# A change to a kernel

A Trainium2 kernel in raw Bass. Each change is traced through the code before it is run; then its result is given, and at the end why.

## The inputs

From the reference program:

~~~python
D_MODEL = 2048
BATCH = 1
SEQ = 256
DEPTH = 1
DEC_BATCH = 8
DEC_SEQ = 4
PAST_LEN = 2048
PAGE_SIZE = 128
D_A = D_MODEL
H_A = 8
DH_A = D_A // H_A
D_B = D_MODEL
G_B = 8
CHUNK = 128
CONV_W = 4
EPS = 1e-6
COLUMN_SPLITS = (("q", D_A), ("k", D_A), ("v", D_A), ("o", D_A), ("za", D_A),
                 ("ig", H_A), ("fg", H_A),
                 ("u", D_B), ("vb", D_B), ("zb", D_B),
                 ("ga", D_MODEL), ("gb", D_MODEL))
kernel_name = "hybrid_mlstm_gmlp_gated_decode_step"
_drawn_inputs = setup_inputs
def setup_inputs(seed: int = 0) -> dict:
    key = jax.random.key(seed)
    ks = jax.random.split(key, 24)
    f32 = jnp.float32
    nrm = lambda k, s, sc: (jax.random.normal(k, s, f32) * sc)
    n_cols = _n_cols()
    return {
        "x_prompt": nrm(ks[0], (BATCH, SEQ, D_MODEL), 1.0),
        "x_sample": nrm(ks[1], (DEC_BATCH, DEC_SEQ, D_MODEL), 1.0),
        "state_mlstm_C": nrm(ks[2], (DEC_BATCH, H_A, DH_A, DH_A), DH_A ** -0.5),
        "state_mlstm_n": nrm(ks[3], (DEC_BATCH, H_A, DH_A), DH_A ** -0.5),
        "state_mlstm_m": nrm(ks[4], (DEC_BATCH, H_A), 1.0),
        "state_conv_qk": nrm(ks[5], (DEC_BATCH, CONV_W - 1, 2 * D_A), 1.0),
        "g_pre": 1.0 + nrm(ks[6], (D_MODEL,), 0.05),
        "w_in": nrm(ks[7], (D_MODEL, n_cols), D_MODEL ** -0.5),
        "b_ig": nrm(ks[8], (H_A,), 0.1),
        "b_fg": jnp.linspace(3.0, 6.0, H_A, dtype=f32) + nrm(ks[9], (H_A,), 0.1),
        "w_conv": nrm(ks[10], (CONV_W, 2 * D_A), CONV_W ** -0.5),
        "b_conv": nrm(ks[11], (2 * D_A,), 0.02),
        "g_head": 1.0 + nrm(ks[12], (H_A, DH_A), 0.05),
        "ln_g": 1.0 + nrm(ks[13], (D_B,), 0.05),
        "ln_b": nrm(ks[14], (D_B,), 0.02),
        "w_s": nrm(ks[15], (G_B, CHUNK, CHUNK), 0.5 * CHUNK ** -0.5),
        "b_s": 1.0 + nrm(ks[16], (G_B, CHUNK), 0.1),
        "w_pa": nrm(ks[17], (D_A, D_MODEL), D_A ** -0.5),
        "w_pb": nrm(ks[18], (D_B, D_MODEL), D_B ** -0.5),
        "w_out": nrm(ks[19], (D_MODEL, D_MODEL), D_MODEL ** -0.5),
        "g_post": 1.0 + nrm(ks[20], (D_MODEL,), 0.05),
    }
def setup_inputs(seed=0):
    import zlib
    import numpy as np
    out = dict(_drawn_inputs(seed))
    spreads = {}
    factors = {'g_head': 3.454, 'ln_b': 2.792}
    for name, (base, spread) in spreads.items():
        noise = np.random.default_rng([zlib.crc32(name.encode()), seed]).standard_normal(out[name].shape)
        drawn = base * np.exp(spread * noise) if base else spread * noise
        out[name] = __import__('jax').numpy.asarray(drawn.astype(out[name].dtype))
    for name, factor in factors.items():
        out[name] = (out[name] * factor).astype(out[name].dtype)
    return out
~~~

## The kernel

This version passes the check below. Parts that the changes do not touch are left out, as marked.

~~~python
import concourse.bass as bass
from concourse import mybir
F32 = mybir.dt.float32
F32R = mybir.dt.float32r
ALU = mybir.AluOpType
ACT = mybir.ActivationFunctionType
ds = bass.ds
P = 128
D = 2048
KT = D // P
HEADS, DH = 8, 256
GROUPS = 8
TP, NB, TS = 256, 8, 4
S = NB * TS
T = TP + S
PW = 256
# ... lines 17 to 20 left out
XPS = HIST + TP
XPW = XPS + NB * (HIST + TS)
CW = XPW - HIST
HALVES = (slice(0, D // 2), slice(D // 2, D))
QUARTERS = tuple(slice(c, c + D // 4) for c in range(0, D, D // 4))
Y_PARTS = ([(P, 0, slice(c, c + D // 4)) for c in (0, D // 4)] + [(P, 0, slice(D // 2, D))]
# ... lines 27 to 32 stand in the diff
COL_Q, COL_K, COL_V, COL_O, COL_ZA = (D * i for i in range(5))
COL_IG = 5 * D
COL_U = COL_IG + 2 * HEADS
COL_VB, COL_ZB, COL_GA, COL_GB = (COL_U + D * i for i in range(1, 5))
V0, G0, MB0, H0, MA0, O0 = 0, 8, 24, 40, 80, 96
V_USE, G_USE, MB_USE, H_USE, MA_USE, O_USE = (0, 0), (4, 4), (12, 12), (20, 20), (44, 36), (52, 44)
PAIRS = 104
class Steps:
    def __init__(self, eng, sem, before=0):
        self.eng, self.sem, self.before, self.n = eng, sem, before, 0
    def __call__(self, ins):
        self.n += 1
        ins.then_inc(self.sem, 1)
        self.eng.wait_ge(self.sem, self.before + self.n)
def build(nc, x_prompt, x_sample, state_C, state_n, state_m, state_conv, g_pre, w_in, b_ig, b_fg,
# ... lines 48 to 51 left out
    class Area:
        def __init__(self, start):
            self.at = start
        def __call__(self, name, shape, dt=F32):
            n = 4
            for s in shape[1:]:
                n *= s
            t = nc.alloc_sbuf_tensor_at(name, shape, dt, offset=self.at)
            self.at += (n + 31) // 32 * 32
            assert self.at <= limit, (name, self.at, limit)
            return t
    fixed = Area(base)
    xh = fixed("xh", [P, KT, T], F32R)
    xl = fixed("xl", [P, KT, T], F32R)
    raw = fixed("raw", [P, CHUNKS, CK, PW])
# ... lines 67 to 83 left out
    nT = fixed("nT", [P, 2, NB * HEADS, 2], F32R)
# ... lines 85 to 89 left out
    phase = y_.at
# ... lines 91 to 116 left out
    ypost_end = b.at
    g = Area(yarea)
# ... lines 119 to 136 left out
    gqs = g("gqs", [96, T])
    gqs4 = g("gqs4", [96, P])
    gdx = g("gdx", [P, HEADS, NB])
    gmn = g("gmn", [HEADS, 1 + NB])
# ... lines 141 to 154 stand in the diff
    kst = a("kst", [P, DH], F32R)
# ... lines 156 to 165 stand in the diff
    vz = a("vz", [P, 2, T])
    og = a("og", [P, 2, T])
    tg = og
# ... lines 169 to 174 stand in the diff
    hst = a("hst", [P, 4, S])
    bcrow = a("bcrow", [P, T + S], F32R)
    ones8h = a("ones8h", [P, P], F32R)
    r3 = a("r3", [P, 3])
    q3 = a("q3", [P, 3])
    f3 = a("f3", [P, 3])
    a = Area(after_part)
# ... lines 182 to 185 left out
    a = Area(phase)
    vf_o = a("vf_o", [P, 2, 2, T])
    assert a.at <= after_part
    a = Area(yarea)
    otok = a("otok", [P, 3, D])
    gpost = a("gpost", [P, D])
    assert a.at <= phase
    xres = Area(base)("xres", [P, 3, D])
    a = Area(phase + 2 * 2 * T * 4)
    osq = a("osq", [P, 3, 8])
    squared = a("squared", [P, 3, PW])
    nout = a("nout", [(NB + 1) * HEADS, DH])
    ps = nc.alloc_psum_tensor("ps", [P, 8, 512], F32)
    def sem(name):
        return nc.alloc_semaphore(name)
    raw_landed = [sem(f"raw_landed{c}") for c in range(CHUNKS)]
    hi_ready, lo_ready, chunk_done = sem("hi_ready"), sem("lo_ready"), sem("chunk_done")
    slot_free = [sem("slot0_free"), sem("slot1_free")]
    x_in, par_in, gin, w_sp_in, ln_in = ([sem(f"x_in{t}") for t in range(3)], sem("par_in"), sem("gin"),
                                         sem("w_sp_in"), sem("ln_in"))
    x_norm_a, x_in_rest, x_sum = sem("x_norm_a"), sem("x_in_rest"), sem("x_sum")
    ws_row, wsb_mm, wsb_set, n_step = sem("ws_row"), sem("wsb_mm"), sem("wsb_set"), sem("n_step")
    n_turn, n_rows, tt_set = sem("n_turn"), sem("n_rows"), sem("tt_set")
    gw_zero, g_in, table_in = sem("gw_zero"), sem("g_in"), sem("table_in")
    consts, const_v, par_t, par_set = sem("consts"), sem("const_v"), sem("par_t"), sem("par_set")
    x_sq, x_var, x_rstd, x_norm, x_t, x_hi, x_lo = (sem(n) for n in (
        "x_sq", "x_var", "x_rstd", "x_norm", "x_t", "x_hi", "x_lo"))
    vf_set, tok_t, tok_ev = sem("vf_set"), sem("tok_t"), sem("tok_ev")
    of_set, otok_t, otok_ev = sem("of_set"), sem("otok_t"), sem("otok_ev")
    gw_hi, gw_lo, g_mm, g_dve, g_act_in, g_act = (sem(n) for n in (
        "gw_hi", "gw_lo", "g_mm", "g_dve", "g_act_in", "g_act"))
    g_rows, g_t, g_set, ws_t, ws_set, v_var, v_rstd, m_out = (sem(n) for n in (
        "g_rows", "g_t", "g_set", "ws_t", "ws_set", "v_var", "v_rstd", "m_out"))
    gb_in, pool_step = sem("gb_in"), sem("pool_step")
    vn_step, vn_ready, sp_mm, sp_used, yg_ready, yg_hi, vr_out, yg_lo = (sem(n) for n in (
        "vn_step", "vn_ready", "sp_mm", "sp_used", "yg_ready", "yg_hi", "vr_out", "yg_lo"))
    ma_sum, ma_hi, ma_lo = sem("ma_sum"), sem("ma_hi"), sem("ma_lo")
    h_const = sem("h_const")
    hst_in, c_in = sem("hst_in"), [sem("c_in0"), sem("c_in1")]
    hist_t, hist_set, bc_row, bc_mm, w_arg, w_exp = (sem(n) for n in (
        "hist_t", "hist_set", "bc_row", "bc_mm", "w_arg", "w_exp"))
    q_ev, k_ev, v_ev, conv_step, silu_q, silu_k, qm_set = (sem(n) for n in (
        "q_ev", "k_ev", "v_ev", "conv_step", "silu_q", "silu_k", "qm_set"))
    ct_t, ct_ev, s_mm, p_set, cn_set, cn_t, cst_ev = (sem(n) for n in (
        "ct_t", "ct_ev", "s_mm", "p_set", "cn_set", "cn_t", "cst_ev"))
    kt_t, kt_ev, kvs_t, kvs_ev, vt_t, vt_ev, num_mm, den_step, r_set, sq_set, var_set, rs_set, f_set = (
        sem(n) for n in ("kt_t", "kt_ev", "kvs_t", "kvs_ev", "vt_t", "vt_ev", "num_mm", "den_step", "r_set",
                         "sq_set", "var_set", "rs_set", "f_set"))
    h_set, ht_t, z_set, gate_set, yf_set, ya_hi, cp_mm, cp_ev, nn_ev, vm_set, cs_mm, cs_ev = (
        sem(n) for n in ("h_set", "ht_t", "z_set", "gate_set", "yf_set", "ya_hi", "cp_mm", "cp_ev",
                         "nn_ev", "vm_set", "cs_mm", "cs_ev"))
# ... lines 237 to 243 stand in the diff
        "x_again", "g_post_in", "o_sq", "osq_set", "o_var", "o_rstd", "y_set", "y_out"))
    def chunked(w):
        return w.rearrange("(c k p) n -> c p k n", k=CK, p=P)
    w_in_v, w_pa_v, w_pb_v, w_out_v = (chunked(w) for w in (w_in, w_pa, w_pb, w_out))
    xp_v = x_prompt.rearrange("o (n p) d -> p (o n) d", p=P)
    xs_v = x_sample.rearrange("b t d -> (b t) d")
    Cs_in = state_C.rearrange("b h (p v) k -> p b h (v k)", p=P)
    Cs_out = C_s.rearrange("b h (p v) k -> p b h (v k)", p=P)
    Cp_out = C_p.rearrange("o h (p v) k -> p (o h) (v k)", p=P)
    conv_in_v = state_conv.rearrange("b r (s n) -> (b r) s n", s=2)
    conv_p_v = conv_p.rearrange("o r (s n) -> (o r) s n", s=2)
    conv_s_v = conv_s.rearrange("b r (s n) -> (b r) s n", s=2)
    block = nc.Block()
    block.__enter__()
# ... lines 258 to 288 stand in the diff
        with sp.Fori(0, GROUPS) as i:
            load_pair(G0 + 2 * i, w_in_v, COL_U + PW * i)
            load_pair(G0 + 1 + 2 * i, w_in_v, COL_ZB + PW * i)
        with sp.Fori(0, 8) as i:
            load_pair(MB0 + 2 * i, w_in_v, COL_GB + PW * i)
# ... lines 294 to 300 stand in the diff
        for i in range(2):
            load_pair(O0 + i, w_out_v, PW * i)
        sp.wait_ge(chunk_done, 4 * O0)
        sp.dma_start(gpost[:], g_post.partition_broadcast(P)).then_inc(g_post_in, 16)
        with sp.Fori(2, 8) as i:
            load_pair(O0 + i, w_out_v, PW * i)
        sp.dma_start(xres[:, 0:2, :], xp_v).then_inc(x_again, 16)
        sp.dma_start(xres[0:S, 2, :], xs_v).then_inc(x_again, 16)
        y_rows = (y_prompt[0, 0:P, :], y_prompt[0, P:TP, :], y_sample.rearrange("b t d -> (b t) d"))
        for k, (n, t, cols) in enumerate(Y_PARTS):
            sp.wait_ge(y_set, k + 1)
            sp.dma_start(y_rows[t][:, cols], otok[0:n, t, cols]).then_inc(y_out, 16)
        sp.wait_ge(y_out, 16 * len(Y_PARTS))
    @block.tensor
    def _(pe):
        def chunk(pair, c, slot, free, mh_, ml_, pieces=None):
            pe.wait_ge(lo_ready, 4 * pair + (c + 1))
            if c == 0 and free is not None:
                pe.wait_ge(slot_free[slot], free)
            for kk in range(CK):
                k = CK * c + kk
                if pieces is not None:
                    pieces(k)
                for j in range(2):
                    out = ps[:, 2 * slot + j, 0:T]
                    cols = slice(P * j, P * j + P)
# ... lines 327 to 331 left out
        def turn(out_bank, src, j):
            for t in range(2):
                pe.transpose(ps[:, out_bank, PW * t + P * j:PW * t + P * j + P],
# ... lines 335 to 369 left out
        def w_s_corners():
            pe.wait_ge(ws_set, 2)
            nc.tensor.matmul(ps[:, 6, 0:S], rep4[:],
                             wsT[:, :, 0:TS], start=True, stop=True).then_inc(ws_t, 1)
# ... lines 374 to 384 left out
        def turn_v(s, pair, reused=True):
            pe.wait_ge(vf_set, pair + 1)
            if reused:
                pe.wait_ge(tok_ev, pair - 1)
# ... lines 389 to 394 left out
        def v_body(i, first=False, second=False):
            for s in range(2):
                for c in range(CHUNKS):
# ... lines 398 to 403 left out
                    if c == 1 and not (first and s == 0):
# ... lines 405 to 408 left out
                        if not (first or second):
                            pe.wait_ge(g_set, 1)
# ... lines 411 to 418 left out
        v_body(0, first=True)
# ... lines 420 to 422 left out
        def g_body(i, first=False):
            for c in range(CHUNKS):
# ... lines 425 to 427 left out
                if c == (3 if first else 2):
# ... lines 429 to 433 left out
                    for j in range(2):
                        cols = slice(P * j, P * j + P)
                        for t in range(2):
                            nc.tensor.matmul(ps[:, 4 + j, P * t:P * t + P], vn[:, t, cols],
                                             wsT[:, ds(i, 1), :].squeeze(1), start=True, stop=True)
                        last = nc.tensor.matmul(ps[:, 4 + j, TP:T], vn[:, 2, cols], wd[:, ds(i, 1), :].squeeze(1),
# ... lines 440 to 443 left out
        g_body(0, first=True)
# ... lines 445 to 453 left out
        def inter(h, b):
            pe.wait_ge(ct_lo, 8 * h + b + 1)
            if b == 0:
                pe.wait_ge(qm_set, h + 1)
            for kh in range(2):
# ... lines 459 to 465 stand in the diff
            pe.wait_ge(vm_set, 8 * h + b + 1)
            if b >= 3:
                pe.wait_ge(cs_ev, 8 * h + b - 2)
            for vh in range(2):
                last = nc.tensor.matmul(ps[:, NEW_BANK[b % 3], DH * vh:DH * vh + DH],
                                        vm[:, b % 4, vh::2], kst[:], start=True, stop=True)
            last.then_inc(cs_mm, 1)
        with pe.Fori(0, HEADS) as h:
            for c in range(CHUNKS):
                chunk(H0 + 5 * h, c, 0, H_USE[0] + 3 * h, xh, xl)
                if c == 2:
                    pe.wait_ge(bc_row, h + 1)
                    pe.wait_ge(hi_ready, 4 * (H0 + 1) + 1 + 20 * h)
                    nc.tensor.matmul(ps[:, X5, 0:T + S], ones8h[:], bcrow[:], start=True, stop=True
                                     ).then_inc(bc_mm, 1)
            for c in range(CHUNKS):
                chunk(H0 + 1 + 5 * h, c, 1, H_USE[1] + 2 * h, xh, xl)
# ... lines 483 to 487 left out
            for c in range(CHUNKS):
                chunk(H0 + 2 + 5 * h, c, 0, H_USE[0] + 1 + 3 * h, xh, xl)
                if c >= 1:
                    inter(h, c - 1)
            for c in range(CHUNKS):
                chunk(H0 + 3 + 5 * h, c, 1, H_USE[1] + 1 + 2 * h, xh, xl)
# ... lines 494 to 571 left out
        def turn_o(s, pair, reused=True):
            pe.wait_ge(of_set, pair + 1)
            if reused:
                pe.wait_ge(otok_ev, pair - 1)
            turn(4 + 2 * s, vf_o[:, s], 0)
            turn(4 + 2 * s, vf_o[:, s], 1).then_inc(otok_t, 1)
        def o_body(i, first=False, second=False):
# ... lines 579 to 592 left out
        o_body(0, first=True)
# ... lines 594 to 598 left out
    def _(act):
        def split_hi(pair, c, first=False):
            act.wait_ge(raw_landed[c], 16 * pair + 16)
            if not first:
                act.wait_ge(chunk_done, 4 * pair - 3 + c)
            nc.scalar.activation(whi[:, c], raw[:, c], ACT.Copy).then_inc(hi_ready, 1)
# ... lines 605 to 621 left out
        split_hi(0, 0, first=True)
# ... lines 623 to 639 left out
        nc.scalar.activation(wg2[:, :, 0:8], wg[:, :, 0:8], ACT.Copy).then_inc(gw_hi, 1)
        nc.scalar.activation(wg2[:, :, 32:40], wg[:, :, 8:16], ACT.Copy).then_inc(gw_hi, 1)
        def v_body(i, first=False, second=False):
            for s in range(2):
                pair = V0 + s + 2 * i
# ... lines 645 to 656 left out
                nc.scalar.activation(vf[:, s], results(s), ACT.Copy).then_inc(vf_set, 1)
                act.wait_ge(vf_set, 2 * i + s + 1)
                act.sem_inc(slot_free[s], 1)
        v_body(0, first=True)
# ... lines 661 to 663 left out
        def g_body(i, first=False):
# ... lines 665 to 668 left out
            nc.scalar.activation(uf[:], results(0), ACT.Copy).then_inc(slot_free[0], 1)
# ... lines 670 to 673 left out
            nc.scalar.activation(yh[:, ds(2 * i, 2), :], yf_g[:], ACT.Copy).then_inc(yg_hi, 1)
        g_body(0, first=True)
# ... lines 676 to 685 left out
        def to_padded(j, slot, done):
            nc.scalar.activation(xp[:, j:j + 2, HIST:XPS], ps[:, 2 * slot:2 * slot + 2, 0:TP],
                                 ACT.Copy).then_inc(done, 1)
            for jj in range(2):
                last = nc.scalar.activation(
                    xp[:, j + jj, XPS:XPW].rearrange("p (b t) -> p b t", t=HIST + TS)[:, :, HIST:],
                    ps[:, 2 * slot + jj, TP:T].rearrange("p (b t) -> p b t", t=TS), ACT.Copy)
                last.then_inc(done, 1)
        def silu(j, done):
            nc.scalar.activation(qk[:, j:j + 2, 0:TP], acc[:, :, 0:TP], ACT.Silu).then_inc(done, 1)
            for jj in range(2):
                nc.scalar.activation(
                    qk[:, j + jj, TP:T].rearrange("p (b t) -> p b t", t=TS),
# ... lines 699 to 709 stand in the diff
                if c == 3:
                    act.wait_ge(w_arg, h + 1)
                    nc.scalar.activation(W[:, 0:416], W[:, 0:416], ACT.Exp).then_inc(w_exp, 1)
            act.wait_ge(h_const, 1)
# ... lines 714 to 716 left out
            for c in range(CHUNKS):
                split_hi(H0 + 2 + 5 * h, c)
                if c == 0:
                    act.wait_ge(wsb_mm, h + 1)
                    nc.scalar.activation(wsb, ps[:, 4, 0:T], ACT.Copy).then_inc(wsb_set, 1)
# ... lines 722 to 727 left out
            for c in range(CHUNKS):
                split_hi(H0 + 3 + 5 * h, c)
# ... lines 730 to 733 left out
            nc.scalar.activation(vz[:], results(0), ACT.Copy).then_inc(v_ev, 1)
            act.wait_ge(v_ev, h + 1)
            act.sem_inc(slot_free[0], 1)
            for c in range(CHUNKS):
                split_hi(H0 + 4 + 5 * h, c)
# ... lines 739 to 745 left out
                if c == 3:
# ... lines 747 to 751 left out
                    nc.scalar.activation(vtok_h[0:S, 2, 0:DH], ps[0:S, 5, DH:2 * DH],
                                         ACT.Copy).then_inc(kvs_ev, 1)
            act.wait_ge(nn_ev, h + 1)
            nc.scalar.activation(og[:], results(1), ACT.Tanh, scale=0.5).then_inc(slot_free[1], 1)
            for c in range(CHUNKS):
                split_hi(H0 + 5 + 5 * h, c)
                if c == 0:
                    act.wait_ge(vt_t, h + 1)
                    nc.scalar.activation(vtok_h[:, 0:2, 0:DH], ps[:, 5, :].rearrange("p (t v) -> p t v", t=2),
                                         ACT.Copy).then_inc(vt_ev, 1)
                    act.wait_ge(inter_mm, 8 * h + 8)
                    nc.scalar.activation(vtok_h[S:2 * S, 2, :], ps[S:2 * S, 4, 0:DH + 2],
                                         ACT.Copy).then_inc(lo_rows, 1)
# ... lines 765 to 781 left out
            nc.scalar.activation(yh[:, ds(2 * h, 2), :], yf[:], ACT.Copy).then_inc(ya_hi, 1)
            act.wait_ge(cp_mm, h + 1)
            nc.scalar.activation(cpo[:], ps[:, 5, :].rearrange("p (v k) -> p v k", v=2),
                                 ACT.Copy).then_inc(cp_ev, 1)
            act.wait_ge(cp_ev, h + 1)
        with act.Fori(0, 8) as i:
# ... lines 788 to 795 left out
            nc.scalar.activation(mh[:, ds(2 * i, 2), :], sm[:], ACT.Copy, scale=0.5).then_inc(ma_hi, 1)
        def squares(s, pair):
            act.wait_ge(otok_t, pair + 1)
# ... lines 799 to 802 left out
        def o_body(i, first=False, second=False, last=False):
            for s in range(2):
# ... lines 805 to 813 left out
                nc.scalar.activation(vf_o[:, s], results(s), ACT.Copy).then_inc(of_set, 1)
# ... lines 815 to 817 left out
        o_body(0, first=True)
        with act.Fori(1, 3) as i:
            o_body(i)
        o_body(3, last=True)
        squares(1, 7)
    @block.vector
    def _(dve):
        def split_lo(pair, c):
            dve.wait_ge(hi_ready, 4 * pair + c + 1)
            nc.vector.tensor_tensor(wlo[:, c], raw[:, c], whi[:, c].bitcast(F32),
                                    ALU.subtract).then_inc(lo_ready, 1)
# ... lines 829 to 859 left out
        for k in range(KT):
# ... lines 861 to 865 left out
            nc.vector.scalar_tensor_tensor(xl[:, k, :], ps[:, x_bank(k), 0:T], par1[:, 32 + k:33 + k],
                                           xh[:, k, :].bitcast(F32), ALU.mult, ALU.subtract).then_inc(x_lo, 1)
        dve.wait_ge(gw_hi, 2)
        for j in range(2):
            nc.vector.tensor_tensor(wg2[:, :, 64 + 32 * j:72 + 32 * j], wg[:, :, 8 * j:8 * j + 8],
                                    wg2[:, :, 32 * j:32 * j + 8].bitcast(F32),
                                    ALU.subtract).then_inc(gw_lo, 1)
        nc.vector.memset(mv[:], 1.0).then_inc(v_var, 1)
        step = Steps(dve, g_dve)
# ... lines 875 to 885 left out
        def gates_b():
# ... lines 887 to 896 left out
            last = smp(gM)[:, :, TS - 1:TS]
            step(nc.vector.scalar_tensor_tensor(gx[:, 0:T], gM[:], -1.0, gbc[:], ALU.mult, ALU.subtract))
            step(nc.vector.tensor_scalar(gx[:, T:T + TP], ga_[:, 0:TP], gM[:, TP - 1:TP], None, ALU.subtract))
            step(nc.vector.tensor_tensor(gx[:, T + TP:2 * T].rearrange("p (b t) -> p b t", t=TS), smp(ga_),
                                         last.broadcast_to([HEADS, NB, TS]), ALU.subtract))
            step(nc.vector.tensor_tensor(gx[:, 2 * T:2 * T + S].rearrange("p (b t) -> p b t", t=TS),
                                         bc(m0[:], 2, [HEADS, NB, TS]), smp(gM), ALU.subtract))
            nc.vector.tensor_tensor(gx[:, 2 * T + S:], m0[:], last.squeeze(2), ALU.subtract
                                    ).then_inc(g_act_in, 1)
            nc.vector.memset(wsr[:].bitcast(F32), 0.0)
            step(nc.vector.memset(nb[:].bitcast(F32), 0.0))
            step(nc.vector.tensor_scalar(nb[0:HEADS, 0:T], gM[:], -1.0, None, ALU.mult))
            nc.vector.scalar_tensor_tensor(nb[LO:LO + HEADS, 0:T], gM[:], -1.0, nb[0:HEADS, 0:T].bitcast(F32),
                                           ALU.mult, ALU.subtract)
            nc.vector.tensor_tensor(gmn[:, 0:1], gbc[:, TP - 1:TP], gM[:, TP - 1:TP], ALU.add)
            step(nc.vector.tensor_tensor(gmn[:, 1:], smp(gbc)[:, :, TS - 1:TS].squeeze(2), last.squeeze(2), ALU.add))
        def gates_c():
# ... lines 914 to 916 left out
            step(nc.vector.tensor_scalar(gqs[64:72, :], gy[:, T:2 * T], DH ** -0.5, None, ALU.mult))
            step(nc.vector.tensor_scalar(wsr[0:HEADS, :], gy[:, T:2 * T], DH ** -0.5, None, ALU.mult))
            nc.vector.scalar_tensor_tensor(wsr[LO:LO + HEADS, :], gy[:, T:2 * T], DH ** -0.5,
                                           wsr[0:HEADS, :].bitcast(F32), ALU.mult, ALU.subtract)
            nc.vector.tensor_copy(gqs4[:].rearrange("p (n s) -> p n s", s=S), bc(gqs[:, TP:T], 1, [96, P // S, S]))
            step(nc.vector.tensor_copy(nb[0:HEADS, T:], gy[:, 2 * T:2 * T + S]))
            nc.vector.tensor_tensor(nb[LO:LO + HEADS, T:], gy[:, 2 * T:2 * T + S], nb[0:HEADS, T:].bitcast(F32),
                                    ALU.subtract)
            nc.vector.tensor_tensor(gdx[0:HEADS], bc(gy[:, 2 * T + S:], 1, [HEADS, HEADS, NB]),
                                    bc(eye8[0:HEADS], 2, [HEADS, HEADS, NB]), ALU.mult).then_inc(g_rows, 1)
        def gates_d():
            n_turned = ps[:, 7, 384:512].rearrange("p (k n) -> p k n", k=2)
            dve.wait_ge(g_t, 1)
# ... lines 930 to 941 stand in the diff
            nc.vector.tensor_copy(rep4[0:TS, 0:S].rearrange("p (b t) -> p b t", t=TS),
                                  bc(ident[0:TS, 0:TS], 1, [TS, NB, TS]))
            for q in range(2):
# ... lines 945 to 947 left out
        def w_s_blocks():
            dve.wait_ge(ws_t, 2)
            nc.vector.tensor_tensor(wd[0:S].rearrange("p g (b t) -> p g b t", t=TS),
                                    bc(ps[0:S, 6, 0:S].rearrange("p (g t) -> p g t", t=TS), 2, [S, GROUPS, NB, TS]),
                                    bc(blk01[:].rearrange("p (b t) -> p b t", t=TS), 1, [S, GROUPS, NB, TS]),
                                    ALU.mult).then_inc(ws_set, 1)
        def from_turned(s, pair, col):
            dve.wait_ge(tok_t, pair + 1)
            b = 4 + 2 * s
            for t in range(2):
                nc.vector.bn_stats(vstat[:, t, ds(pair, 1), :], ps[:, b, PW * t:PW * t + PW])
            nc.vector.bn_stats(vstat[0:S, 2, ds(pair, 1), :], ps[0:S, b + 1, 0:PW])
            nc.vector.tensor_copy(vtok[:, 0:2, ds(col, PW)], ps[:, b, :].rearrange("p (t v) -> p t v", t=2))
            nc.vector.tensor_copy(vtok[0:S, 2, ds(col, PW)], ps[0:S, b + 1, 0:PW]).then_inc(tok_ev, 1)
        def v_body(i, small={}):
            for s in range(2):
                for c in range(CHUNKS):
                    split_lo(V0 + 1 + s + 2 * i, c)
                    if c == 1 and (s, c, 0) not in small:
                        from_turned(1 - s, 2 * i + s - 1, 2 * PW * i + PW * (s - 1))
# ... lines 968 to 973 left out
        def layer_norm_stats():
# ... lines 975 to 980 left out
            nc.vector.tensor_scalar(stat[:], mv[:, :, 1:2].squeeze(2), EPS, None, ALU.add).then_inc(v_var, 1)
            nc.vector.tensor_scalar(nmu[:], mv[:, :, 0:1].squeeze(2), -1.0, None, ALU.mult).then_inc(v_var, 1)
        def g_body(i, first=False):
# ... lines 984 to 995 left out
            col = ds(DH * i, DH)
# ... lines 997 to 1004 left out
            nc.vector.tensor_tensor(vn[0:S, 2, :], vn[0:S, 2, :], lnb[0:S, col], ALU.add).then_inc(vn_ready, 1)
            for c in range(1 if first else 0, CHUNKS):
                split_lo(G0 + 1 + 2 * i, c)
            for c in range(CHUNKS):
                split_lo(G0 + 2 + 2 * i, c)
                if c == 0:
                    dve.wait_ge(sp_mm, i + 1)
                    dve.wait_ge(slot_free[0], G_USE[0] + i + 1)
                    nc.vector.tensor_tensor(tt_g[:, :, 0:TP].rearrange("p j (n t) -> p j n t", t=P),
                                            ps[:, 4:6, 0:TP].rearrange("p j (n t) -> p j n t", t=P),
                                            bsb[:, ds(i, 1), :].unsqueeze(1).broadcast_to([P, 2, 2, P]), ALU.add)
                    nc.vector.tensor_tensor(tt_g[:, :, TP:T].rearrange("p j (n t) -> p j n t", t=TS),
                                            ps[:, 4:6, TP:T].rearrange("p j (n t) -> p j n t", t=TS),
                                            bsb[:, ds(i, 1), 0:TS].unsqueeze(1).broadcast_to([P, 2, NB, TS]),
# ... lines 1019 to 1025 left out
            nc.vector.tensor_tensor(yl[:, ds(2 * i, 2), :], yf_g[:], yh[:, ds(2 * i, 2), :].bitcast(F32),
                                    ALU.subtract).then_inc(yg_lo, 1)
        g_body(0, first=True)
        with dve.Fori(1, GROUPS) as i:
            g_body(i)
        with dve.Fori(0, 8) as i:
# ... lines 1032 to 1036 left out
            dve.wait_ge(part_free, i + 1)
            nc.vector.scalar_tensor_tensor(part[:], tg[:], 1.0, ps[:, 2:4, 0:T], ALU.add,
                                           ALU.mult).then_inc(slot_free[1], 1)
        dve.wait_ge(vr_out, 32 * GROUPS)
        nc.vector.memset(qm[:].bitcast(F32), 0.0)
        nc.vector.memset(CTh[:].bitcast(F32), 0.0)
        nc.vector.memset(xp[:, :, 0:HIST], 0.0)
# ... lines 1044 to 1050 stand in the diff
        nc.vector.memset(q3[:], 1.0)
        nc.vector.memset(f3[:], 1.0)
        nc.vector.memset(W[:], 0.0)
        nc.vector.memset(ones8h[:].bitcast(F32), 1.0).then_inc(h_const, 1)
# ... lines 1055 to 1066 left out
                    ins.then_inc(conv_step, 1)
        def own(part_):
            return qm[:, :, part_:part_ + NB * (2 * S + TS)].rearrange(
                "p k (b x) -> p k b x", x=2 * S + TS)[:, :, :, 0:TS]
# ... lines 1071 to 1086 stand in the diff
            nc.vector.tensor_scalar(vm[:, b % 4, :], vst[:].bitcast(F32), mask8[:, b:b + 1], None,
                                    ALU.mult).then_inc(vm_set, 1)
        def add_state(h, b):
            dve.wait_ge(cs_mm, 8 * h + b + 1)
            nc.vector.scalar_tensor_tensor(Cin[:, b], Cin[:, b], dec_bc[:, ds(8 * h + b, 1)],
                                           ps[:, NEW_BANK[b % 3], :].rearrange("p (v k) -> p v k", v=2),
                                           ALU.mult, ALU.add).then_inc(cs_ev, 1)
        with dve.Fori(0, HEADS) as h:
            nc.vector.tensor_scalar(bcrow[:], nb[:].bitcast(F32), eye8[:, ds(h, 1)], None, ALU.mult).then_inc(bc_row, 1)
            for c in range(CHUNKS):
                split_lo(H0 + 1 + 5 * h, c)
                if c == 1:
# ... lines 1099 to 1102 left out
                    for j in range(4):
                        last = nc.vector.tensor_copy(
                            xp[:, j, XPS:XPW].rearrange("p (b t) -> p b t", t=HIST + TS)[:, :, 0:HIST],
                            hT[:, j, 0:HIST * NB].rearrange("p (b t) -> p b t", t=HIST))
                    last.then_inc(hist_set, 1)
                if c == 2:
                    dve.wait_ge(bc_mm, h + 1)
                    nc.vector.tensor_copy(scb[:], bc(ps[:, 5, T:T + S], 1, [P, 2, S]))
                    nc.vector.tensor_scalar(W[:, P:TP], ps[:, 5, P:TP], gq[:, 0, ds(h, 1)], None, ALU.add)
                    for t, (lo, n, at, mask) in enumerate(((0, P, 0, 0), (P, P, TP, 0), (TP, S, 384, P))):
                        last = nc.vector.scalar_tensor_tensor(
                            W[:, at:at + n], ps[:, 5, lo:lo + n], gq[:, t, ds(h, 1)], keep_w[:, mask:mask + n],
                            ALU.add, ALU.min)
# ... lines 1116 to 1124 stand in the diff
                    dve.wait_ge(q_ev, 3 * h + 3)
                    dve.wait_ge(hist_set, h + 1)
                    conv(h, 0, 0, (0, 1))
                if c == 1:
                    conv(h, 0, 0, (2, 3))
# ... lines 1130 to 1148 stand in the diff
                    conv(h, 2, 16, (2, 3))
                if c == 2:
                    nc.vector.tensor_copy(cn[:, :, 0:3], xp[:, :, TP:XPS])
                    for j in range(4):
                        last = nc.vector.tensor_copy(
                            cn[:, j, 3:27].rearrange("p (b t) -> p b t", t=3),
                            xp[:, j, XPS:XPW].rearrange("p (b t) -> p b t", t=HIST + TS)[:, :, TS:])
# ... lines 1156 to 1159 left out
                if c == 3:
                    dve.wait_ge(silu_k, 3 * h + 3)
                    nc.vector.tensor_copy(kv4[:, 0].rearrange("p j (n s) -> p j n s", s=S),
                                          bc(qk[:, 2:4, TP:T], 2, [P, 2, P // S, S])).then_inc(kv4_set, 1)
                    dve.wait_ge(wsb_set, h + 1)
                    for j in range(2):
                        nc.vector.scalar_tensor_tensor(
                            acc[:, j, 0:TP], qk[:, 2 + j, 0:TP], 1.0, wsb[:, 0:TP], ALU.mult, ALU.mult,
                            accum_out=nacc[:, j, NB, ds(h, 1)])
                    ns = Steps(dve, n_step, 2 * h)
                    ns(nc.vector.tensor_tensor(scb[:], qk[:, 2:4, TP:T], bc(wsb[:, TP:T], 1, [P, 2, S]), ALU.mult))
                    added = og[:, 1, TP:TP + 2 * NB].rearrange("p (k b) -> p k b", k=2)
                    ns(nc.vector.tensor_reduce(added, scb[:].rearrange("p k (b t) -> p k b t", t=TS),
                                               mybir.AxisListType.X, ALU.add))
                    of_head = nacc[:, :, 0:NB, ds(h, 1)].squeeze(3)
                    nc.vector.tensor_tensor(of_head, of_head, added, ALU.add).then_inc(nn_ev, 1)
            for c in range(CHUNKS):
                split_lo(H0 + 4 + 5 * h, c)
                if c == 2:
                    dve.wait_ge(v_ev, h + 1)
# ... lines 1180 to 1185 stand in the diff
                    nc.vector.scalar_tensor_tensor(W[:, 0:384], ps[:, 5, 0:384], DH ** -0.5, W[:, 0:384],
                                                   ALU.mult, ALU.mult)
                    nc.vector.tensor_copy(W[S:2 * S, 384:416], ident[S:2 * S, S:2 * S])
                    nc.vector.scalar_tensor_tensor(W[0:S, 384:416], ps[0:S, 5, 384:416], DH ** -0.5,
                                                   W[0:S, 384:416], ALU.mult, ALU.mult).then_inc(p_set, 1)
                if c == 3:
                    dve.wait_ge(kvs_ev, h + 1)
                    for rows in (slice(S, 2 * S), slice(3 * S, P)):
                        nc.vector.scalar_tensor_tensor(kst[rows], ps[rows, 5, 0:DH], gq[rows, 2, ds(h + 64, 1)],
                                                       kst[rows].bitcast(F32), ALU.mult, ALU.subtract)
                    nc.vector.tensor_tensor(vst[2 * S:P], ps[2 * S:P, 5, DH:2 * DH], vst[2 * S:P].bitcast(F32),
                                            ALU.subtract).then_inc(st_lo, 1)
# ... lines 1198 to 1200 left out
            for c in range(CHUNKS):
                split_lo(H0 + 5 + 5 * h, c)
# ... lines 1203 to 1207 left out
                if c == 1:
# ... lines 1209 to 1215 left out
                    den(nc.vector.tensor_tensor(q3[:], q3[:], gq[:, :, ds(h + 32, 1)].squeeze(2), ALU.max))
# ... lines 1217 to 1238 left out
            nc.vector.tensor_tensor(yl[:, ds(2 * h, 2), :], yf[:], yh[:, ds(2 * h, 2), :].bitcast(F32),
                                    ALU.subtract).then_inc(ya_lo, 1)
# ... lines 1241 to 1246 left out
        with dve.Fori(0, 8) as i:
# ... lines 1248 to 1259 left out
            nc.vector.scalar_tensor_tensor(ml[:, ds(2 * i, 2), :], sm[:], 0.5,
                                           mh[:, ds(2 * i, 2), :].bitcast(F32), ALU.mult,
                                           ALU.subtract).then_inc(ma_lo, 1)
        def from_turned_o(s, pair, col):
            dve.wait_ge(o_sq, pair + 1)
# ... lines 1265 to 1269 left out
        def o_body(i, first=False, last=False):
# ... lines 1271 to 1282 left out
        o_body(0, first=True)
        with dve.Fori(1, 3) as i:
            o_body(i)
        o_body(3, last=True)
# ... lines 1287 to 1297 left out
    def _(pool):
        step = Steps(pool, pool_step)
# ... lines 1300 to 1341 left out
        step(nc.gpsimd.memset(blk01[:], 1.0))
        select(tri01[:], [[1, P]], 0, -1, 0.0)
        select(blk01[:], [[1, S]], 0, -1, 0.0)
        nc.gpsimd.affine_select(out=blk01[:].rearrange("p (b t) -> p b t", t=TS),
                                in_=blk01[:].rearrange("p (b t) -> p b t", t=TS), compare_op=ALU.is_ge,
                                fill=0.0, base=0, pattern=[[-TS, NB], [0, TS]],
# ... lines 1348 to 1359 left out
        with pool.Fori(0, GROUPS) as i:
            pool.wait_ge(vn_ready, i + 1)
            pool.nop(nofuse=True)
# ... lines 1363 to 1365 left out
        def load_c(h, half_):
            pool.dma_start(Cin[:, 4 * half_:4 * half_ + 4].rearrange("p b v k -> p b (v k)"),
                           Cs_in[:, 4 * half_:4 * half_ + 4, ds(h, 1)].rearrange("p b o n -> p (b o) n")).then_inc(c_in[half_], 16)
        def blocks_of(rows, h, s, g):
            return rows[:, s, ds(DH * h, DH)].rearrange("r (a f) -> r a f", a=2)[:, :, g:g + S]
        def load_hist(h):
            for g in range(0, P, S):
# ... lines 1373 to 1378 stand in the diff
        pool.wait_ge(vr_out, 32 * GROUPS)
        load_c(0, 0)
# ... lines 1381 to 1386 stand in the diff
            pool.dma_start(part_d[ds(i, 1)].squeeze(0), part[:].rearrange("p j t -> p (j t)")).then_inc(part_out, 16)
            pool.wait_ge(part_out, 16 * i + 16)
            pool.sem_inc(part_free, 1)
        def h_body(h, more=True):
            pool.wait_ge(cst_ev, h + 1)
            pool.nop(nofuse=True)
            for g in range(0, P, S):
                for s in range(2):
                    pool.dma_start(blocks_of(conv_p_v, h, s, g), cst[g:g + 3, 2 * s:2 * s + 2, :]).then_inc(cst_out, 16)
                    pool.dma_start(blocks_of(conv_s_v, h, s, g), cst[g + 3:g + 27, 2 * s:2 * s + 2, :]
# ... lines 1397 to 1425 stand in the diff
        def load_part(i):
            pool.dma_start(part[:].rearrange("p j t -> p (j t)"), part_d[ds(i, 1)].squeeze(0)).then_inc(part_in, 16)
        load_part(0)
        with pool.Fori(1, 8) as i:
            pool.wait_ge(ma_sum, i)
            pool.nop(nofuse=True)
# ... lines 1432 to 1437 left out
        for s, n in ((m_out, 2), (vr_out, 16), (cst_out, 128), (nn_out, 2), (cp_out, 8), (cs_out[0], 8),
                     (cs_out[1], 8)):
# ... lines 1440 to 1443 left out
_OUTS = [(1, TP, D), (NB, TS, D), (1, HEADS, DH, DH), (1, HEADS, DH), (1, HEADS), (1, HIST, 2 * D), (1, P, D),
         (NB, HEADS, DH, DH), (NB, HEADS, DH), (NB, HEADS), (NB, HIST, 2 * D), (NB, TS, D)]
def kernel(**inputs):
# ... lines 1447 to 1456 left out
    for n, shape in enumerate(_OUTS):
        args.append(nc.dram_tensor(f"out_{n}_dram", shape, F32, kind="ExternalOutput").ap())
# ... lines 1459 to 1461 left out
~~~

## The check

Each version is built for the chip and then run in the instruction-level simulator with its race detector on. The run must end, and the outputs must be finite and agree with the reference within bounds. A version can fail by a data race, a semaphore race, a deadlock, NaN or inf, wrong values, a read of memory that it has not written, or a refusal by the build. The simulator fills memory that was never written with NaN and refuses most reads of bytes that still belong to an earlier tile. The race detector takes semaphore waits and drains, with what follows from them, as order. Queue order serves between TensorE's matmuls and transposes, except in the row-tile case below; on another engine it does not order a compute instruction's write after an earlier compute instruction's read, whatever the distance. It also counts as data races, when nothing orders them, two engines on one PSUM bank and 32-partition quadrant, reads included; two matmuls from different row tiles of one tiling mode into one bank and quadrant; and two Pool instructions in which different Q7 cores both read or both write the same 16 partitions, the cores being counted from each operand's start partition. A wait on an engine's compute instruction covers its earlier compute instructions. Most reads of SBUF or PSUM bytes last written under another tensor's name are refused, padding included.

## Change 1, to the kernel above

~~~diff
--- before.py
+++ after.py
@@ -27,6 +27,10 @@
            + [(P, 1, slice(c, c + D // 2)) for c in (0, D // 2)] + [(S, 2, slice(0, D))])
 LO = 32
 NEW_BANK = (2, 3, 5)
+BLOCK_LOADS = 16
+def rows_of(g):
+    return slice(32 * g, 32 * g + 32)
+KEY_BLOCKS = [(rows_of(n // 2), rows_of(n % 4), n % 2, n // 4) for n in range(8)]
 EPS = 1e-6
 MASKED = -30000.0
 NEVER = -3.0e38
@@ -141,14 +145,14 @@
     ones8 = g("ones8", [P, P])
     assert g.at <= phase
     a = Area(phase)
+    Xb = a("Xb", [P, NB, 8, 2, 32])
     part = a("part", [P, 2, T])
     part_d = nc.dram_tensor("part_d", (8, P, 2 * T), F32)
-    a = Area(phase)
-    Xb = a("Xb", [P, 8, 4, 64])
     after_part = a.at
     a = Area(after_part)
     Cin = a("Cin", [P, NB, 2, DH])
-    Yb = a("Yb", [P, 2, 4, NB, 64])
+    CTl = nc.alloc_sbuf_tensor_at("CTl", [P, 2, 2, DH], F32R, offset=a.at)
+    Yb = a("Yb", [P, 2, 2, DH])
     CTh = a("CTh", [P, 2, DH + 2], F32R)
     ktok = a("ktok", [P, 3, DH])
     vtok_h = a("vtok_h", [P, 3, DH + 2])
@@ -156,10 +160,10 @@
     vst = a("vst", [P, DH], F32R)
     W = a("W", [P, 512])
     scb = a("scb", [P, 2, S])
+    qp = a("qp", [P, 2, S])
     qk = a("qk", [P, 4, T])
     vm = nc.alloc_sbuf_tensor_at("vm", [P, 4, XPW], F32R, offset=a.at)[:, :, 4:4 + DH]
     xp = a("xp", [P, 4, XPW])
-    cpo = nc.alloc_sbuf_tensor_at("cpo", [P, 2, DH], F32, offset=a.at)
     kv4 = a("kv4", [P, 2, 2, P])
     hb = a("hb", [P, 3, DH])
     acc = hb[:].rearrange("p t d -> p (t d)")[:, 0:2 * XPW].rearrange("p (j c) -> p j c", j=2)
@@ -169,6 +173,7 @@
     wsb = og[:, 0, :]
     yf = og
     qm = a("qm", [P, 2, S + NB * (2 * S + TS)], F32R)
+    cpo = a("cpo", [P, 2, DH])
     cn = a("cn", [P, 4, S])
     cst = a("cst", [P, 4, S])
     hT = a("hT", [P, 4, S])
@@ -237,7 +242,7 @@
     q_step, ct_lo, lo_rows = sem("q_step"), sem("ct_lo"), sem("lo_rows")
     inter_mm = sem("inter_mm")
     ya_lo, st_lo, kv4_set = sem("ya_lo"), sem("st_lo"), sem("kv4_set")
-    xb_set, y_in = sem("xb_set"), [sem("y_in0"), sem("y_in1")]
+    block_in, block_turned = [sem("block_in0"), sem("block_in1")], sem("block_turned")
     part_free, part_out, part_in = sem("part_free"), sem("part_out"), sem("part_in")
     cst_out, cp_out, nn_out, cs_out = sem("cst_out"), sem("cp_out"), sem("nn_out"), [sem("cs_out0"), sem("cs_out1")]
     x_again, g_post_in, o_sq, osq_set, o_var, o_rstd, y_set, y_out = (sem(n) for n in (
@@ -258,31 +263,19 @@
     def x_bank(k):
         return 2 + k % 6
     def of_c(b):
-        return Yb[:, :, :, b, :]
-    def by_group(t):
-        return t[:, :, 0:DH].rearrange("p k (g r) -> p k g r", g=4)
+        return Yb[:, b % 2]
     @block.sync
     def _(sp):
         sp.dma_start(xt[:, 0, :], xp_v[:, 0, :]).then_inc(x_in[0], 16)
         sp.dma_start(xt[0:S, 2, :], xs_v).then_inc(x_in[2], 16)
         sp.dma_start(xt[:, 1, HALVES[0]], xp_v[:, 1, HALVES[0]]).then_inc(x_in[1], 16)
         sp.dma_start(xt[:, 1, HALVES[1]], xp_v[:, 1, HALVES[1]]).then_inc(x_in_rest, 16)
-        def move_blocks(h, half_, g):
-            if g == 0:
-                sp.wait_ge(xb_set, 8 * h + 4 * half_ + 4)
-                sp.nop(nofuse=True)
-            rows = slice(32 * g, 32 * g + 32)
-            for to in range(4):
-                sp.dma_start(Yb[32 * to:32 * to + 32, :, g, 4 * half_:4 * half_ + 4, :],
-                             Xb[rows].rearrange("p (k g) b r -> p k g b r", g=4)[:, :, to]).then_inc(y_in[half_], 16)
-        def load_pair(pair, w, col, first=False, after=None):
+        def load_pair(pair, w, col, first=False):
             for c in range(CHUNKS):
                 if not first:
                     sp.wait_ge(lo_ready, 4 * pair - 3 + c)
                     sp.nop(nofuse=True)
                 sp.dma_start(raw[:, c], w[c, :, :, ds(col, PW)]).then_inc(raw_landed[c], 16)
-                if after is not None:
-                    move_blocks(*after, c)
         load_pair(V0, w_in_v, COL_VB, first=True)
         with sp.Fori(1, 8) as i:
             load_pair(V0 + i, w_in_v, COL_VB + PW * i)
@@ -294,7 +287,7 @@
             load_pair(MB0 + 1 + 2 * i, w_pb_v, PW * i)
         with sp.Fori(0, HEADS) as h:
             for j, col in enumerate((COL_Q, COL_K, COL_V, COL_O, COL_ZA)):
-                load_pair(H0 + j + 5 * h, w_in_v, col + PW * h, after=(h, j - 2) if j in (2, 3) else None)
+                load_pair(H0 + j + 5 * h, w_in_v, col + PW * h)
         with sp.Fori(0, 8) as i:
             load_pair(MA0 + 2 * i, w_in_v, COL_GA + PW * i)
             load_pair(MA0 + 1 + 2 * i, w_pa_v, PW * i)
@@ -459,7 +452,7 @@
                 nc.tensor.matmul(ps[:, X4, 0:DH + 2], qm[:, kh, 2 * S * b:2 * S * b + P], CTh[:, kh, :],
                                  start=(b == 0 and kh == 0), stop=False, skip_group_check=True)
                 last = nc.tensor.matmul(ps[:, X4, 0:DH], qm[:, kh, 2 * S * b:2 * S * b + P],
-                                        of_c(b)[:, kh].bitcast(F32R), start=False,
+                                        CTl[:, b % 2, kh], start=False,
                                         stop=(b == NB - 1 and kh == 1), skip_group_check=True)
             last.then_inc(inter_mm, 1)
         def new_state(h, b):
@@ -699,11 +692,10 @@
                     acc[:, jj, XPS:XPW].rearrange("p (b t) -> p b t", t=HIST + TS)[:, :, 0:TS],
                     ACT.Silu).then_inc(done, 1)
         def ct_copy(h, b):
-            if b % 4 == 0:
-                act.wait_ge(y_in[b // 4], 256 * h + 256)
+            act.wait_ge(block_turned, 8 * h + b + 1)
             if b > 0:
                 act.wait_ge(inter_mm, 8 * h + b)
-            nc.scalar.activation(by_group(CTh), of_c(b), ACT.Copy).then_inc(ct_ev, 1)
+            nc.scalar.activation(CTh[:, :, 0:DH], of_c(b), ACT.Copy).then_inc(ct_ev, 1)
         with act.Fori(0, HEADS) as h:
             for c in range(CHUNKS):
                 split_hi(H0 + 1 + 5 * h, c)
@@ -930,12 +922,15 @@
             nc.vector.tensor_copy(gq[:, 0:2, :], ps[:, 5, 256:448].rearrange("p (t q) -> p t q", t=2))
             nc.vector.tensor_copy(dec_bc[:], ps[:, 5, 448:512])
             nc.vector.tensor_copy(gq[:, 2, :], ps[:, 7, 256:352])
-            step(nc.vector.tensor_copy(nT[:, :, :, 0], n_turned))
+            for out_, in_, kt_out, kt_in in KEY_BLOCKS:
+                last = nc.vector.tensor_copy(nT[out_, kt_out, :, 1].bitcast(F32), n_turned[in_, kt_in, :])
+            step(last)
+            step(nc.vector.tensor_copy(nT[:, :, :, 0], nT[:, :, :, 1].bitcast(F32)))
             nc.vector.tensor_tensor(nacc[:, :, 0:NB, :], n_turned.rearrange("p k (b h) -> p k b h", h=HEADS),
                                     bc(dec_bc[:].rearrange("p (h b) -> p b h", b=NB), 1, [P, 2, NB, HEADS]),
                                     ALU.mult)
-            nc.vector.tensor_tensor(nT[:, :, :, 1], n_turned, nT[:, :, :, 0].bitcast(F32), ALU.subtract
-                                    ).then_inc(g_set, 1)
+            nc.vector.tensor_tensor(nT[:, :, :, 1], nT[:, :, :, 1].bitcast(F32), nT[:, :, :, 0].bitcast(F32),
+                                    ALU.subtract).then_inc(g_set, 1)
         def w_s_masked():
             dve.wait_ge(ws_t, 1)
             dve.wait_ge(consts, 2)
@@ -1044,7 +1039,6 @@
         nc.vector.memset(vtok_h[:, 2, 0:DH], 0.0)
         nc.vector.memset(vtok_h[:, :, DH:DH + 1], 1.0)
         nc.vector.memset(vtok_h[:, :, DH + 1:DH + 2], 0.0)
-        dve.wait_ge(part_free, 9)
         nc.vector.memset(hb[:], 0.0)
         nc.vector.memset(cn[:, :, 27:S], 0.0)
         nc.vector.memset(r3[:], 1.0)
@@ -1071,16 +1065,15 @@
         def ct_split(h, b):
             dve.wait_ge(ct_ev, 8 * h + b + 1)
             nc.vector.tensor_copy(CTh[:, :, DH:DH + 2], nT[:, :, ds(h + 8 * b, 1), :].squeeze(2).bitcast(F32))
-            nc.vector.tensor_tensor(of_c(b).bitcast(F32R), of_c(b), by_group(CTh).bitcast(F32),
+            nc.vector.tensor_tensor(CTl[:, b % 2], of_c(b), CTh[:, :, 0:DH].bitcast(F32),
                                     ALU.subtract).then_inc(ct_lo, 1)
         def turn_blocks(h, b):
             if b % 4 == 0:
-                dve.wait_ge(c_in[b // 4], 16 * h + 16)
-            if b == 4:
-                dve.wait_ge(y_in[0], 256 * h + 256)
-            for vh in range(2):
-                last = nc.vector.transpose(Xb[:, :, b % 4, vh::2], Cin[:, b, vh, :])
-            last.then_inc(xb_set, 1)
+                dve.wait_ge(block_in[b // 4], BLOCK_LOADS * 16 * (h + 1))
+            if b >= 2:
+                dve.wait_ge(inter_mm, 8 * h + b - 1)
+            nc.vector.transpose(of_c(b).rearrange("p k (j s) -> p j k s", s=32),
+                                Xb[:, b]).then_inc(block_turned, 1)
         def of_sequence(h, b):
             if b >= 4:
                 dve.wait_ge(cs_mm, 8 * h + b - 3)
@@ -1116,9 +1109,6 @@
                     last.then_inc(w_arg, 1)
                     nc.vector.tensor_scalar(bcrow[:, 0:T], wsr[:].bitcast(F32), eye8[:, ds(h, 1)], None,
                                             ALU.mult).then_inc(ws_row, 1)
-                if c >= 2:
-                    for b in (2 * c - 4, 2 * c - 3):
-                        turn_blocks(h, b)
             for c in range(CHUNKS):
                 split_lo(H0 + 2 + 5 * h, c)
                 if c == 0:
@@ -1130,19 +1120,20 @@
                 if c == 3:
                     dve.wait_ge(silu_q, 3 * h + 3)
                     qs = Steps(dve, q_step, 2 * h)
-                    qs(nc.vector.tensor_tensor(scb[:], qk[:, 0:2, TP:T], scb[:], ALU.mult))
-                    scaled = scb[:].rearrange("p k (b t) -> p k b t", t=TS)
+                    for out_, in_, kt_out, kt_in in KEY_BLOCKS:
+                        last = nc.vector.tensor_tensor(qp[out_, kt_out, :], qk[in_, kt_in, TP:T], scb[in_, kt_in, :],
+                                                       ALU.mult)
+                    qs(last)
+                    scaled = qp[:].rearrange("p k (b t) -> p k b t", t=TS)
                     qs(nc.vector.tensor_copy(own(0), scaled))
                     last = nc.vector.tensor_tensor(own(S), scaled, own(0).bitcast(F32), ALU.subtract)
                     last.then_inc(qm_set, 1)
-                    for b in (4, 5):
-                        turn_blocks(h, b)
+                    turn_blocks(h, 0)
             for c in range(CHUNKS):
                 split_lo(H0 + 3 + 5 * h, c)
                 ct_split(h, c)
+                turn_blocks(h, c + 1)
                 if c == 0:
-                    for b in (6, 7):
-                        turn_blocks(h, b)
                     dve.wait_ge(k_ev, 3 * h + 3)
                     conv(h, 2, 16, (0, 1))
                 if c == 1:
@@ -1180,6 +1171,8 @@
                     nc.vector.tensor_copy(kv4[:, 1].rearrange("p j (n s) -> p j n s", s=S),
                                           bc(vz[:, :, TP:T], 2, [P, 2, P // S, S])).then_inc(kv4_set, 1)
                 ct_split(h, 4 + c)
+                if c < 3:
+                    turn_blocks(h, 5 + c)
                 if c == 0:
                     dve.wait_ge(s_mm, h + 1)
                     dve.wait_ge(w_exp, h + 1)
@@ -1373,6 +1366,13 @@
                 for s in range(2):
                     pool.dma_start(hst[g:g + HIST * NB, 2 * s:2 * s + 2, :], blocks_of(conv_in_v, h, s, g)
                                    ).then_inc(hst_in, 16)
+        C_blocks = state_C.rearrange("b h (j s) k -> s b h j k", s=32)
+        def load_blocks(h, half_):
+            for b in range(4 * half_, 4 * half_ + 4):
+                for g in range(4):
+                    pool.dma_start(Xb[rows_of(g), b].rearrange("s j k r -> s j (k r)"),
+                                   C_blocks[:, b, ds(h, 1), :, 64 * g:64 * g + 64].squeeze(1)
+                                   ).then_inc(block_in[half_], 16)
         pool.sem_inc(part_free, 1)
         pool.wait_ge(yg_lo, GROUPS)
         pool.wait_ge(tt_set, GROUPS)
@@ -1381,6 +1381,8 @@
         load_c(0, 1)
         step(nc.gpsimd.memset(hst[:], 0.0))
         load_hist(0)
+        load_blocks(0, 0)
+        load_blocks(0, 1)
         with pool.Fori(0, 8) as i:
             pool.wait_ge(slot_free[1], MB_USE[1] + 1 + i)
             pool.nop(nofuse=True)
@@ -1397,29 +1399,28 @@
                                    ).then_inc(cst_out, 16)
             if more:
                 load_hist(h + 1)
+                for half_ in range(2):
+                    pool.wait_ge(block_turned, 8 * h + 4 * half_ + 4)
+                    pool.nop(nofuse=True)
+                    load_blocks(h + 1, half_)
             pool.wait_ge(var_set, h + 1)
             nc.gpsimd.tensor_tensor(rstd[:], stat[:], half[:], ALU.pow).then_inc(rs_set, 1)
-            def store_c(half_):
+            pool.wait_ge(cp_ev, h + 1)
+            pool.nop(nofuse=True)
+            pool.dma_start(Cp_out[:, ds(h, 1)].rearrange("p o n -> p (o n)"),
+                           cpo[:].rearrange("p v k -> p (v k)")).then_inc(cp_out, 16)
+            for half_ in range(2):
                 pool.wait_ge(cs_ev, 8 * h + 4 * half_ + 4)
                 pool.nop(nofuse=True)
                 pool.dma_start(Cs_out[:, 4 * half_:4 * half_ + 4, ds(h, 1)].rearrange("p b o n -> p (b o) n"),
                                Cin[:, 4 * half_:4 * half_ + 4].rearrange("p b v k -> p b (v k)")).then_inc(cs_out[half_], 16)
-            store_c(0)
-            if more:
-                pool.wait_ge(cs_out[0], 16 * h + 16)
-                pool.nop(nofuse=True)
-                load_c(h + 1, 0)
-            pool.wait_ge(cp_ev, h + 1)
-            pool.nop(nofuse=True)
-            pool.dma_start(Cp_out[:, ds(h, 1)].rearrange("p o n -> p (o n)"),
-                           cpo[:].rearrange("p v k -> p (v k)")).then_inc(cp_out, 16)
-            store_c(1)
             if more:
                 pool.wait_ge(cst_out, 256 * h + 256)
                 pool.wait_ge(cp_out, 16 * h + 16)
-                pool.wait_ge(cs_out[1], 16 * h + 16)
-                pool.nop(nofuse=True)
-                load_c(h + 1, 1)
+                for half_ in range(2):
+                    pool.wait_ge(cs_out[half_], 16 * h + 16)
+                    pool.nop(nofuse=True)
+                    load_c(h + 1, half_)
         with pool.Fori(0, HEADS - 1) as h:
             h_body(h)
         h_body(HEADS - 1, more=False)
~~~

### Trace

1. Hunks in order.
 - `BLOCK_LOADS`, `rows_of` and `KEY_BLOCKS` are new.
 - `Xb` becomes [P,8,8,2,32] at `phase`, with `part` behind it.
 - `Yb` shrinks to two slots and `CTl` shares its bytes. `qp` is new, and `cpo` leaves the bytes of `kv4`.
 - Semaphores `xb_set` and `y_in` go; `block_in` and `block_turned` come.
 - SP loses `move_blocks`.
 - PE reads `CTl` in `inter`. ACT's `ct_copy` waits on `block_turned`.
 - DVE: `nT` is permuted, `part_free` 9 is no longer awaited, `turn_blocks` reads `Xb` instead of `Cin`, `qp` is permuted, and the turns move to later chunks.
 - Pool gains `load_blocks`, and its stores and `load_c` are reordered.

2. Space. `Xb` is 8*8*2*32*4 = 16384 B and `part` is 2304 B, so `after_part` goes from phase+8192 to phase+18688, which is +10496. `Yb` goes from 16384 to 4096 B (-12288), `qp` adds 256 and `cpo` adds 2048. Net growth is 512 B. The total cannot be formed because `fixed` is partly left out. `vf_o` needs 4608 B, under its assert.

3. Is the data layout right? `load_blocks` puts C[v=32j+s, key=64g+32k+r] at `Xb[32g+s, b, j, k, r]`. The destination view [32,8,64] matches the source [32,8,64] after `squeeze(1)`. The 32x32 transposes give `Yb[32g+r, k, 32j+s]`, so row 32g+r of tile k holds key 64g+32k+r.
 `KEY_BLOCKS` entry n=5 is out rows 64..95, tile 1: key 64*2+32 = 160. Its input is rows 32..63, tile 1: 128+32 = 160. Entry n=0 gives 0 and 0; n=7 gives 224 and 224. `qp` and `nT` use the same table, so the contraction agrees, and v stays in natural order for `CTh`.

4. Are the permuted operations legal? `qk[in_, ...]` and `scb[in_, ...]` start in the same quadrant, so the Vector page's two-input hazard does not arise; only the output is in another. The `nT` copies have one PSUM input. `step(last)` covers all eight before `nT[..., 0]` is formed, and the next `step` covers that before the subtract. Nothing is left open there.

5. `Yb` and `CTl` by name: `turn_blocks` writes `Yb[b%2]`, `ct_copy` and `ct_split` read it as `Yb`, `ct_split` writes `CTl[b%2]` at the same addresses, and PE reads `CTl`. Each read follows a write under its own name. The in-place subtract reads and writes matching elements.

6. Can slots be overwritten early? turn(h,2) waits `inter_mm` 8h+1, so inter(h,0) has read slot 0. turn(h,7) waits 8h+6, so inter(h,5) is done. turn(h+1,0) has no such wait, but DVE has passed `silu_q` for head h+1, which ACT increments after its own `inter_mm` 8h+8. That covers both slots and the PE reads of `qm`.

7. Deadlock? DVE runs turn 0, then split 0, turn 1, split 1, turn 2. Split 1 needs `ct_copy(h,1)`, which needs `block_turned` 8h+2 (already given) and `inter_mm` 8h+1. PE runs inter(h,0) after chunk 1 of pair H0+2, whose halves were split one loop earlier. At the last trip, split 7 follows turn 7. The ACT call sites are left out; the printed waits form no cycle.

8. Counts: four b times four g is 16 DMAs per half, so 256 per head, equal to `BLOCK_LOADS * 16`. Head h+1's loads are issued only after `block_turned` 8h+4 or 8h+8, after DVE's full wait on the earlier ones. No increment of the next head can satisfy the earlier wait.

9. Removed waits. `dve.wait_ge(part_free, 9)` protected `Xb` writes over `part`; these are now disjoint, so its removal costs nothing there.
 The old `turn_blocks` also had `dve.wait_ge(c_in[b // 4], 16 * h + 16)`. What replaces it for `Cin`? The new one waits on `block_in`, which counts only loads into `Xb`.

10. Who still reads `Cin`? `add_state` runs `scalar_tensor_tensor(Cin[:, b], Cin[:, b], ...)` after `dve.wait_ge(cs_mm, 8 * h + b + 1)` only. `cs_mm` comes from PE, which waits `vm_set` (DVE) and `cs_ev` (DVE). None of these follows `c_in`.
 `load_c` increments `c_in`, and no printed line waits on it any more. Does `block_in` imply it? For h=0, `load_c(0, 0)` is issued before `load_blocks(0, 0)` on the Pool queue, yet the DMA page says two DMAs through the same engine are not ordered and that only the full completion semaphore is. For head 1, `load_c(1, 0)` is even issued after `load_blocks(1, 0)`, behind `cs_out[0]` 16. DVE could pass every printed wait with `Cin` still holding head 0's state. So the DMA write to `Cin` and DVE's read and write are unordered.
 Left-out lines might hold another `c_in` wait, but the earlier code had its need met in `turn_blocks`, and the diff adds none.

11. Did the same wait carry anything else? Pool's `cst_out` and `cp_out` waits preceded `load_c(h + 1, 1)`, and through `c_in[1]` they reached DVE and then ACT. Now `load_blocks(h + 1, ...)` is issued before those waits, so ACT's next write of `cpo` has no printed order after the store DMA that reads it. The next `cst` write looks equally exposed. Both are further unordered pairs of the same kind.

12. Weighing: layout, slot reuse, counts and names hold in the printed lines. The fault is the lost `c_in` wait, unordered on every schedule and hence visible to a race detector, first at `add_state` of head 0 against `load_c(0, 0)`. Stale state values could follow in later heads but would be met after it. The forecast is a data race on `Cin`. The remaining doubt is an unseen wait.

Verdict before the run: it fails with a data race (chance of passing: 6 in 100).

### Result

The version failed with a data race.

~~~text
RaceCondition: Single-core race (core 0)
READ(Cin_120) without proper synchronization with prior op WRITE(Cin_120) that updates c_in0 to 32, but this READ only waited on c_in0 >= 16. The prior op is SDMA packets on SWDGE queue 0 (qPoolDynamic) engines 0,1,2,3,4,5,6,7,8,9,10,11,12,13,14,15 (#136 on engine 0).
Prior Instruction I-6795 :  PL DMACopy out=[dt.float32@Cin_120_set:[[4096, 128], [512, 4], [1, 512]], R64[Pool_bcreg0_lo:Pool_bcreg0_hi]] in=[dt.float32@in_state_mlstm_C_dram_set:R[Pool_tmp_6604][[512, 128], [524288, 4], [1, 512]], R64[Pool_bcreg0_lo:Pool_bcreg0_hi]] queue=qPoolDynamic mode=Copy oob_is_err=True cce_op=AluOpType.bypass single_packet=False ant_dge_precooked=False  update:S[c_in0]+=16
Current Instruction I-5989 : DVE TensorScalarPtr out=[dt.float32@Cin_120_set:[[4096, 128], [1, 512]]] in=[dt.float32@Cin_120_set:[[4096, 128], [1, 512]], dt.float32@dec_bc_67_set:R[DVE_tmp_5992][[64, 128], [1, 1]], dt.float32@ps_set+1024:[[4096, 128], [1, 512]]] op0=AluOpType.mult reverse0=False op1=AluOpType.add reverse1=False apply_transpose=False is_tensor_scalar_addr=False is_scalar_tensor_tensor=True is_tensor_tensor_scan=False negate_second_output=False  update:S[cs_ev]++1
~~~

## Trying a fix

Steps 9 and 10 found it. The message needs `c_in0` 32, head 1's `load_c`, before DVE's `add_state` read; only 16 is covered. One DVE wait on both `c_in` halves before `cn` restores that order and likely carries `cst_out` and `cp_out` to ACT.

~~~diff
--- before.py
+++ after.py
@@ -1140,4 +1140,6 @@
                     conv(h, 2, 16, (2, 3))
                 if c == 2:
+                    for half_ in range(2):
+                        dve.wait_ge(c_in[half_], 16 * h + 16)
                     nc.vector.tensor_copy(cn[:, :, 0:3], xp[:, :, TP:XPS])
                     for j in range(4):
~~~

Every `add_state` comes later on DVE, so each half of `Cin` has landed. Pool issues `load_c(h + 1, half_)` on events of head h alone, so the wait closes no cycle, and the next increment follows it through `cs_ev`. `cst` should follow on DVE itself, and `cpo` through `nn_ev`. The remaining risk is an overlap in the moved areas, or another order that the old waits carried, seen only in later heads or phases. Chance of passing: 77 in 100.

The patched version passed the check.

The run confirms that the two waits on `c_in` give the order the check asked for; the patched version was not run on a chip. The patch cures the fault and keeps the block loads. DVE waits for both halves at one place before `cn`, which for `add_state` alone could be later and half by half. "Every `add_state` comes later on DVE" rests on call sites left out. That `cpo` needed this order was not tested alone.

## Why change 1 failed

The old `turn_blocks` waited `c_in[b // 4]` for `16 * h + 16` before it read `Cin`, and that wait also protected `add_state`. The change takes `turn_blocks` to `Xb` behind `block_in`, and the wait goes with it.

Step 10 holds for head 1 but not for head 0. `load_c(0, 0)` is issued before `load_blocks(0, 0)` on the Pool queue. By the DMA page of the Trainium skill, a SWDGE DMA posts increments on all 16 engines, each landing after every earlier write of its engine. The full `block_in` count therefore likely covers head 0's load. In `h_body`, `load_c(h + 1, half_)` comes after `load_blocks(h + 1, half_)`, so there the count says nothing of `Cin`.

The deciding rule, from the same page, is that a full increment says the data has landed, and DVE waited for none that follows head 1's load. A chip is exposed too: `add_state` could read head 0's state, or the late load could overwrite its sum (not run).

The trace in hindsight. Steps 9 and 10 decided it.

Step 12 is false in "first at `add_state` of head 0 against `load_c(0, 0)`": the message names the write that takes c_in0 to 32, head 1's load, with 16 already covered. Step 10's head 0 argument led there; it cited the unordered DMAs but missed the strongly ordered increments of the later block loads.

Step 11's `cpo` and `cst` doubts were not reported, and its "Both are further unordered pairs of the same kind" is not supported. The `cst` stores of head h are issued before `load_blocks(h + 1, ...)`, so the full `block_in` count likely covers them by the same rule. For `cpo`, the instruction that gives `rs_set` for head h+1 comes on Pool after its `cp_out` wait of head h. That likely orders ACT's next write, though the waits on `rs_set` are left out. The patched version likely closes both: `load_c(h + 1, half_)` follows the `cst_out` and `cp_out` waits, and DVE waits for both halves before it writes `cn`. The way from there to ACT is `nn_ev`; the pass shows only that the checker found no race. Steps 2, 7 and 11 leaned on left-out lines.

To carry over. When a reader moves to a new buffer and takes its DMA wait along, list every other access to the old buffer that relied on that wait, and test a later trip as well as the first: the full count of DMAs issued later may cover the first load, and where the issue order is reversed it does not cover the next.
